# A change to a kernel

A Trainium2 kernel in raw Bass. Each change is traced through the code before it is run; then its result is given, and at the end why.

## The inputs

From the reference program:

~~~python
D_MODEL = 1024
BATCH = 1
SEQ = 1024
DEPTH = 1
DEC_BATCH = 8
DEC_SEQ = 4
PAST_LEN = 8192
PAGE_SIZE = 128
S5_WIDTH = D_MODEL // 4
S5_GROUP = 16
S5_GROUPS = S5_WIDTH // S5_GROUP
S5_STATE = 64
S5_DT_MIN = 1e-3
S5_DT_MAX = 1e-1
RW_WIDTH = D_MODEL // 2
RW_HEAD = 64
RW_HEADS = RW_WIDTH // RW_HEAD
RW_DECAY_LORA = 32
RW_AAA_LORA = 32
RW_GATE_LORA = 64
RW_COLS = 3 * RW_WIDTH + RW_DECAY_LORA + RW_AAA_LORA + RW_GATE_LORA
RW_SPLITS = (RW_WIDTH, 2 * RW_WIDTH, 3 * RW_WIDTH, 3 * RW_WIDTH + RW_DECAY_LORA,
             3 * RW_WIDTH + RW_DECAY_LORA + RW_AAA_LORA)
RW_GN_EPS = 1e-5 * RW_HEAD
HG_WIDTH = D_MODEL // 4
HG_HEAD = 64
HG_HEADS = HG_WIDTH // HG_HEAD
HG_CHUNK = 16
HG_GATE_FLOOR = 1e-30
N_BRANCH = 3
IN_COLS = S5_WIDTH + RW_COLS + 4 * HG_WIDTH + N_BRANCH * D_MODEL
D_FF = 256 * ((8 * D_MODEL // 3 + 255) // 256)
CONV_W = 3
RMS_EPS = 1e-6
F32 = jnp.float32
kernel_name = 'hybrid_s5_rwkv7_hgrn2_convffn_step'
~~~

The reference program's inputs, by name, type and shape:

~~~text
x_prompt: float32 [1, 1024, 1024]
x_sample: float32 [8, 4, 1024]
c_prompt: float32 [1, 1024]
c_sample: float32 [8, 1024]
state_s5: float32 [1, 8, 16, 64, 2]
state_rwkv_shift: float32 [1, 8, 1664]
state_rwkv: float32 [1, 8, 8, 64, 64]
state_hgrn: float32 [1, 8, 4, 64, 64]
state_ffn_conv: float32 [1, 8, 2, 5632]
w_ada: float32 [1, 1024, 6144]
b_ada: float32 [1, 6144]
g_mix: float32 [1, 1024]
g_ffn: float32 [1, 1024]
w_in: float32 [1, 1024, 6016]
s5_lambda_re: float32 [1, 16, 64]
s5_lambda_im: float32 [1, 16, 64]
s5_log_dt: float32 [1, 16]
s5_b_re: float32 [1, 16, 64, 16]
s5_b_im: float32 [1, 16, 64, 16]
s5_c_re: float32 [1, 16, 16, 64]
s5_c_im: float32 [1, 16, 16, 64]
s5_d: float32 [1, 256]
s5_w_glu: float32 [1, 256, 256]
s5_b_glu: float32 [1, 256]
rw_mu: float32 [1, 1664]
rw_w0: float32 [1, 512]
rw_w2: float32 [1, 32, 512]
rw_a0: float32 [1, 512]
rw_a2: float32 [1, 32, 512]
rw_g2: float32 [1, 64, 512]
rw_k_k: float32 [1, 512]
rw_k_a: float32 [1, 512]
rw_r_k: float32 [1, 8, 64]
rw_ln_w: float32 [1, 512]
rw_ln_b: float32 [1, 512]
hg_lb: float32 [1, 256]
hg_norm: float32 [1, 256]
w_lift_a: float32 [1, 256, 1024]
w_lift_b: float32 [1, 512, 1024]
w_lift_c: float32 [1, 256, 1024]
w_out: float32 [1, 1024, 1024]
w_up: float32 [1, 1024, 5632]
conv_w: float32 [1, 3, 5632]
conv_b: float32 [1, 5632]
w_down: float32 [1, 2816, 1024]
final_g: float32 [1024]
~~~

## The kernel

This version passes the check below. Parts that the changes do not touch are left out, as marked.

~~~python
import math
from contextlib import ExitStack
import concourse.bass as bass
from concourse import mybir
F32 = mybir.dt.float32
BF16 = mybir.dt.bfloat16
ALU = mybir.AluOpType
ACT = mybir.ActivationFunctionType
MUL, ADD, SUB, MAX = ALU.mult, ALU.add, ALU.subtract, ALU.max
P = 128
D = 1024
KT = D // P
# ... lines 13 to 79 left out
def trunk(nc, I, O):
# ... lines 81 to 83 left out
    with ctx:
# ... lines 85 to 92 left out
        ident = sb("ident", [P, P])
# ... lines 94 to 123 left out
        ps = ctx.enter_context(nc.psum_tensor("ps", [P, 8, 512], F32))
        pb = [ps[:, i, :] for i in range(8)]
# ... lines 126 to 130 left out
        def par(name, j=0, n=1, lo=0, hi=P):
            for t, rows in enumerate(ROWS):
                at = 0
                for nm, k in rows:
                    if nm == name:
                        return PAR[lo:hi, t, at + j:at + j + n]
# ... lines 137 to 239 left out
        index = {(k, c): i for i, (k, c, _) in enumerate(chunks)}
        signals = [0]
        for _, _, n in chunks:
# ... lines 243 to 278 left out
        def freed_by(i):
            k, c, _ = chunks[i]
# ... lines 281 to 289 left out
        for i, (k, c, _) in enumerate(chunks):
# ... lines 291 to 432 left out
        def down_t1(half, k0, k1):
            homes_ = (carve(21056, 2 * HT), carve(22640, HT), Yf[:, 7392:7392 + 2 * HT]), (carve(24220, 6 * HT),)
            for (lo, hi), home in zip(T1_PARTS[half], homes_[half]):
                if lo <= k0 and k1 <= hi:
                    return tiles(home)[:, k0 - lo:k1 - lo, :]
# ... lines 438 to 475 left out
        def _(sp):
# ... lines 477 to 486 left out
            def weights(i):
                k, c, _ = chunks[i]
# ... lines 489 to 542 left out
            for lo, hi, nm in ((0, 32, "rw_w2"), (32, 64, "rw_a2"), (64, 128, "rw_g2")):
                sp.dma_start(Lw[lo:hi, :], I[nm][0]).then_inc(sem("mixer_in"), 16)
# ... lines 545 to 575 left out
            for i in range(index[("out", 1)], len(chunks)):
                k, c, _ = chunks[i]
# ... lines 578 to 613 left out
        def _(pool):
# ... lines 615 to 620 left out
            for m in (ident[:], sel[:], cs32):
                step(pool.memset(m, 0.0))
            step(pool.affine_select(out=ident[:], in_=ident[:], compare_op=ALU.not_equal, fill=1.0, base=0,
# ... lines 624 to 751 left out
                    sub_set(n, 7)
                    w_step(S124[0][0], S124[0][1], AE[0], ADD)
                    w_step(S124[0][2], AE[1], S124[0][1], SUB)
                    pool.wait_ge(sem("gemm_done"), product(E - 1, 5))
                    w_step(S124[1][0], S124[1][1], AO[0], ADD)
                    fourth_input(4, E - 1, 6)
                    pool.wait_ge(sem("gemm_done"), product(E - 1, 7))
                    w_step(S124[1][2], AO[1], S124[1][1], SUB)
                pool.wait_ge(sem("gemm_done"), sub_product(n, 6, SUB_ORDER[-1]))
                if E == HALVES[1][0]:
                    for q in range(2):
                        pool.wait_ge(sem(f"x_put{q}"), 64)
                sub_set(n, 4)
                if E + 2 in (HALVES[0][1], HALVES[1][1]):
                    half = (HALVES[0][1], HALVES[1][1]).index(E + 2)
                    K, i = down_k(half), index[("down", (HALVES[half][0], 0))]
                    pool.wait_ge(sem(f"w_in{i % 2}"), loads[i])
                    pool.wait_ge(sem("gemm_done"), sub_product(n, 7, SUB_ORDER[-1]))
                    S1, S2, S4 = down_s(half, 0)
                    D11, D12, D21, D22 = down_blocks(half, 0)
                    d_step(half, 1, S1, D21, D22, ADD)
                    for k in range(K):
                        d_step(half, 2 + k, down_t1(half, k, k + 1), down_in(half, 0, 1, k, k + 1), down_in(half, 0, 0, k, k + 1), SUB)
                    pool.wait_ge(sem("gemm_done"), flat_product(E, 5))
                    d_step(half, 2 + K, S2, S1, D11, SUB)
                    d_step(half, 3 + K, D21, D11, D21, SUB)
                    if half:
                        pool.wait_ge(sem("gemm_done"), flat_product(E, 3))
                    d_step(half, 4 + K, S4, D12, S2, SUB)
                    if half:
                        continue
                    i = index[("up", E + 2)]
                    AE, AO = blocks(E + 2), blocks(E + 3)
                    pool.wait_ge(sem(f"w_in{i % 2}"), loads[i])
                    w_step(AE[2], AE[0], AE[2], SUB)
                    w_step(AO[2], AO[0], AO[2], SUB)
                    pool.wait_ge(sem("gemm_done"), down_product(0, 3, 2))
                    for A, S2 in zip((AE, AO), second_sums(n + 1)):
                        w_step(S2, A[3], A[2], SUB)
                    sub_set(n + 1, 6)
                    sub_set(n + 1, 7)
                    S2E, S2O = second_sums(n + 1)
                    w_step(S124[0][0], S2E, AE[0], ADD)
                    pool.wait_ge(sem("res_ev"), down_ev(0, 3, 7))
                    w_step(S124[0][2], AE[1], S2E, SUB)
                    w_step(S124[1][0], S2O, AO[0], ADD)
                    w_step(S124[1][2], AO[1], S2O, SUB)
                    continue
                i = index[("up", E + 2)]
                AE, AO = blocks(E + 2), blocks(E + 3)
                pool.wait_ge(sem(f"w_in{i % 2}"), loads[i])
                pool.wait_ge(sem("gemm_done"), sub_product(n, 7, SUB_ORDER[-1]))
                w_step(AE[2], AE[0], AE[2], SUB)
                w_step(AO[2], AO[0], AO[2], SUB)
                w_step(S124[0][1], AE[3], AE[2], SUB)
                w_step(S124[1][1], AO[3], AO[2], SUB)
                sub_set(n + 1, 6)
                pool.wait_ge(sem("gemm_done"), sub_product(n, 4, SUB_ORDER[-1]))
                sub_set(n + 1, 7)
                w_step(S124[0][0], S124[0][1], AE[0], ADD)
                pool.wait_ge(sem("gemm_done"), flat_product(E, 3))
                w_step(S124[0][2], AE[1], S124[0][1], SUB)
                pool.wait_ge(sem("gemm_done"), flat_product(O_, 5))
                w_step(S124[1][0], S124[1][1], AO[0], ADD)
                pool.wait_ge(sem("gemm_done"), flat_product(O_, 3))
                w_step(S124[1][2], AO[1], S124[1][1], SUB)
        @block.tensor
        def _(pe):
            readers = {}
            last_read = {}
            def take(*banks):
                for b in banks:
                    if b in last_read:
                        pe.wait_ge(sem(last_read[b][0]), last_read[b][1])
            def give(name, *banks):
                readers[name] = readers.get(name, 0) + 1
                for b in banks:
                    last_read[b] = (name, readers[name])
            def mm(out, lhsT, rhs, start=True, stop=True):
                return nc.tensor.matmul(out, lhsT, rhs, start=start, stop=stop, skip_group_check=True)
# ... lines 832 to 837 stand in the diff
                    b = ring[0] % 6
                    ring[0] += 1
                    take(b)
                    for k in range(nk):
                        m = mm(pb[b][:, 0:GW], w[:, k, c0:c0 + P], rhs(k)[:, gcol(g)], k == 0, k == nk - 1)
                    m.then_inc(sem("gemm_done"), 1)
                    give(reader, b)
            def arrived(i):
                pe.wait_ge(sem(arrival(i)), loads[i])
            def gates_part(c, n, k0, k1, b=None):
                b = 6 + n % 2 if b is None else b
                if k0 == 0:
                    arrived(index[("gate", c)])
                    take(b)
                w8 = wslot(index[("gate", c)], 0, 8, P * gate_tiles(c)[1])
                for k in range(k0, k1):
                    m = mm(pb[b][:, 0:GW], w8[:, k, P * (n // G):P * (n // G + 1)], hT[:, k, gcol(n % G)],
                           k == 0, k == KT - 1)
                if k1 == KT:
                    m.then_inc(sem("gemm_done"), 1)
                    give("gate_ev", b)
            pe.wait_ge(sem("consts_ready"), 2)
            pe.wait_ge(sem("c_in"), 32)
            for k in range(KT):
                m = turn(pb[7][:, NSEQ * k:NSEQ * (k + 1)], crow[0:NSEQ, P * k:P * (k + 1)])
            m.then_inc(sem("rows_turned"), 1)
            give("cs_ready", 7)
            def turn_x(*tiles):
                for i in tiles:
                    n = xrows(i)
                    pe.wait_ge(sem(f"x_in{i // 4 if i < 8 else 1}"), 64 if i < 4 else 80)
                    for half in range(2):
                        b = 2 * (i % 3) + half
                        take(b)
                        for q in range(4):
                            k = 4 * half + q
                            m = turn(pb[b][:, P * q:P * q + n], xrow(i)[:, P * k:P * (k + 1)])
                        m.then_inc(sem("x_turned"), 1)
                        give("x_ev", b)
            def ada_rows(c, b):
                i = index[("ada", c)]
                arrived(i)
                w = wslot(i, 0, 8, 512)
                take(b)
                for h in range(2):
                    for q in range(4):
                        m = mm(pb[b][32 * q:32 * q + 32, :], (cs32 if c < 8 else cs32b)[:, 4 * h + q, :], w[:, 4 * h + q, :], h == 0, h == 1)
                m.then_inc(sem("gemm_done"), 1)
                give("ada_ev", b)
            def ada_cols(c, b):
                pe.wait_ge(sem("ada_ev"), c + 1)
                row = adaT[:, c % 2, :] if c < 4 else adaT2[:, c % 2, :] if c < 8 else adaT3
                at = 4 * c if c < 4 else 0
                if c >= 4:
                    take(b)
                for q in range(4):
                    t = at + q
                    m = mm(pb[b][:, NSEQ * t:NSEQ * (t + 1)], row[:, P * q:P * (q + 1)], sel[:, :])
                m.then_inc(sem("ada_done"), 1)
                if c >= 4:
                    give("mod_rest", b)
            pe.wait_ge(sem("cs_ready"), 1)
            turn_x(0, 1, 2, 3, 4)
            ada_rows(0, 6)
            turn_x(5, 6, 7)
            ada_rows(1, 7)
            turn_x(8)
            pe.wait_ge(sem("consts_ready"), 4)
            take(4, 5)
            pe.wait_ge(sem("small_in"), 16 * N_SMALL)
            for t in range(3):
                m = turn(pb[4][:, P * t:P * (t + 1)], rows[:, t, :])
            m.then_inc(sem("rows_turned"), 1)
            give("par_ready", 4)
            for k in range(RT):
                turn(pb[5][:, NS * k:NS * (k + 1)], shrow[0:NS, P * k:P * (k + 1)])
            for ri in range(2):
                for j in range(NJ):
                    m = turn(pb[5][:, 128 + NS * (NJ * ri + j):128 + NS * (NJ * ri + j + 1)],
                             s5row[0:NS, 256 * j + ri:256 * (j + 1):2])
# ... lines 918 to 983 left out
            for q in range(4):
                m = rep4(7, slice(2 * q, 2 * q + 2), ident[:, 32 * q:32 * q + 32], par("s5_d", 0, 2))
# ... lines 986 to 1152 left out
            for j in range(4):
# ... lines 1154 to 1169 left out
                def gates(lo, hi):
                    for n in range(lo // KT, (hi - 1) // KT + 1):
                        gates_part(4 + 2 * j + n // 6, n % 6, max(lo - KT * n, 0), min(hi - KT * n, KT))
# ... lines 1173 to 1209 left out
                def values_b(bt):
                    take(0, 1)
                    for kind, src in ((0, Vp), (1, Bp)):
                        for c, par_, i, hp, sd in both(bt):
                            m = mm(pb[par_][sd, col64(4 * kind + i)], src[hp, c, :], idS[hp, :])
                    m.then_inc(sem("tk_done"), 1)
                    give("tk_ev", 0, 1)
                def x_turned(bt, b):
                    take(b, b + 1)
                    for c, par_, i, hp, sd in both(bt):
                        m = mm(pb[b + par_][hp, col64(i)], X[sd, pos(c), :], idS[sd, :])
                    m.then_inc(sem("tk_done"), 1)
                    give("tk_ev", b, b + 1)
                gates(0, 3)
                pe.wait_ge(sem("pads_ready"), 4 * j + 2)
                with_a_r(Bp, 0, 2)
                gates(3, 6)
                pe.wait_ge(sem("pads_ready"), 4 * j + 3)
                take(0, 1)
                for bt in range(2):
                    for c, par_, i, hp, sd in both(bt):
                        m = mm(pb[par_][sd, col64(c // 2)], Kp[hp, c, :], idS[hp, :])
                m.then_inc(sem("tk_done"), 1)
                give("tk_ev", 0, 1)
                gates(6, 8)
                with_a_r(Bp, 1, 4)
                gates(8, 11)
                pe.wait_ge(sem("la_ev"), 5 * j + 1)
                x_turned(0, 0)
                gates(11, 14)
                x_turned(1, 2)
                gates(14, 16)
                with_a_r(Kp, 0, 4)
                gates(16, 19)
                pe.wait_ge(sem("pads_ready"), 4 * j + 4)
                values_b(0)
                gates(19, 22)
                with_a_r(Kp, 1, 2)
                gates(22, 24)
                values_b(1)
                take(4, 5)
                for bt in range(2):
                    for c, par_, i, hp, sd in both(bt):
                        m = mm(pb[4 + bt][hp, col64(4 * par_ + i)], ARp[hp, c, 0, :], idS[hp, :])
                m.then_inc(sem("tk_done"), 1)
                give("tk_ev", 4, 5)
                def yy(l, s):
                    pe.wait_ge(sem("lt_ready"), level_at(j, l, s))
                    if l > 1:
                        pe.wait_ge(sem("zx_ev"), 8 * j + 2 * (l - 2) + s + 1)
                    take(2 * s, 2 * s + 1)
                    for c, par_, i, hp, sd in both(s):
                        m = mm(pb[2 * s + par_][hp, col64(i)], LT[sd, lane(c), :], X[sd, pos(c), :])
                    m.then_inc(sem("yy_done"), 1)
                    give("yy_ev", 2 * s, 2 * s + 1)
                def zt_ready(l, s):
                    pe.wait_ge(sem("yy_ev"), level_at(j, l, s))
                    if l == 1:
                        pe.wait_ge(sem("tk_ev"), 6 * j + 2 + s)
                    else:
                        pe.wait_ge(sem("zt_ev"), level_at(j, l - 1, s))
                def zx(l, s):
                    zt_ready(l, s)
                    take(2 * s, 2 * s + 1)
                    for c, par_, i, hp, sd in both(s):
                        m = mm(pb[2 * s + par_][sd, col64(4 + i)], XT[hp, lane(c), :], Yb[hp, lane(c), :])
                    m.then_inc(sem("zx_done"), 1)
                    give("zx_ev", 2 * s, 2 * s + 1)
                def xt_turned(l, s):
                    pe.wait_ge(sem("zx_ev"), 8 * j + 2 * (l - 1) + s + 1)
                    take(4, 5)
                    for c, par_, i, hp, sd in both(s):
                        m = mm(pb[4 + par_][hp, col64(4 * s + i)], X[sd, pos(c), :], idS[sd, :])
                    m.then_inc(sem("zt_done"), 1)
                    give("zt_ev", 4, 5)
                def zt(l, s):
                    zt_ready(l, s)
                    take(4 + s)
                    for c, par_, i, hp, sd in both(s):
                        m = mm(pb[4 + s][hp, col64(4 * par_ + i)], Yb[hp, lane(c), :], XT[hp, lane(c), :])
# ... lines 1290 to 1300 stand in the diff
                m.then_inc(sem("wy_done"), 1)
                give("wy_ev", 6, 7)
                for l in range(1, last):
                    for s in range(2):
                        zx(l, s)
                        k = 3 * KT + 3 * (2 * (l - 1) + s)
                        gates(k, k + 3)
                        yy(l + 1, s)
                        xt_turned(l, s)
                gates(48, 52)
                zt(last, 0)
                zt(last, 1)
                pe.wait_ge(sem("cs_ready"), 2)
                ada_rows(8 + j, 7)
                pe.wait_ge(sem("tk_ev"), 6 * (j + 1))
                for s in range(2):
                    pe.wait_ge(sem("zt_ev"), level_at(j, last, s))
                    if s == 0:
                        take(0, 1)
                    for c, par_, i, hp, sd in both(s):
                        m = mm(pb[par_][sd, col64(c // 2)], XT[hp, lane(c), :], LTm[hp, lane(c), :])
                    if s:
                        m.then_inc(sem("wy_done"), 1)
                        give("wy_ev", 0, 1)
                    else:
                        take(2, 3)
                        pe.wait_ge(sem("wy_ev"), 2 * j + 1)
                    for c, par_, i, hp, sd in both(s):
                        m = mm(pb[2 + par_][sd, col64(c // 2)], XT[hp, lane(c), :], W0[hp, pos(c), :])
                m.then_inc(sem("wy_done"), 1)
                give("u0_ev", 2, 3)
                take(4, 5)
                for s in range(2):
                    for c, par_, i, hp, sd in both(s):
                        mm(pb[4 + par_][hp, col64(c // 2)], Kt_[sd, pos(c), :], vb(c, 0)[sd, :], c < 2, False)
                pe.wait_ge(sem("wy_ev"), 2 * (j + 1))
                take(0, 1)
                gates(52, 54)
                for s in range(2):
                    for c, par_, i, hp, sd in both(s):
                        m = mm(pb[par_][hp, col64(c // 2)], YT[sd, pos(c), :], vb(c, 1)[sd, :])
                m.then_inc(sem("gm_done"), 1)
                give("gm_ev", 0, 1)
                pe.wait_ge(sem("u0_ev"), j + 1)
                for s in range(2):
                    for c, par_, i, hp, sd in both(s):
                        m = mm(pb[4 + par_][hp, col64(c // 2)], vb(c, 1)[sd, :], U0[sd, pos(c), :], False, False)
                m.then_inc(sem("gm_done"), 1)
                readers["s_ready"] = 16 * j + 15
                give("s_ready", 4, 5)
                def quads(c):
                    for x in (c, c + 1):
                        for hh in range(2):
                            yield x, x % 2, half_of(hh), side(x, hh)
                def y_part(c):
                    for x, par_, hp, sd in quads(c):
                        mm(pb[2 + par_][hp, col64(x // 2)], vb(x, 0)[sd, :], KA[sd, lane(x), 1, :], c == 0, False)
                    for x, par_, hp, sd in quads(c):
                        m = mm(pb[2 + par_][hp, col64(x // 2)], U0[sd, pos(x), :], LA[sd, lane(x), 1, :], False, False)
                    return m
                def ar_part(s):
                    for c, par_, i, hp, sd in both(s):
                        m = mm(pb[par_][hp, col64(c // 2)], YT[sd, pos(c), :], LA[sd, lane(c), 1, :])
                    return m
                def y_carried(c):
                    return heads(lambda hp: mm(pb[2 + c % 2][hp, col64(c // 2)], Sb[hp, c - 1, :], ARp[hp, c, 1, :], False, True))
                gt1 = pb[1][:, 320:320 + P].rearrange("p (a t) -> p a t", a=2)
                take(2, 3)
                for c in range(0, 8, 2):
# ... lines 1370 to 1375 stand in the diff
                    heads(lambda hp: mm(pb[4 + par_][hp, col64(i)], Gm[hp, pos(c), :], Sb[hp, c - 1, :], False, True))\
                        .then_inc(sem("ds_done"), 1)
                    if c == 1:
                        y_part(8)
                        y_part(10)
                    elif c == 2:
                        y_part(12)
                        y_part(14).then_inc(sem("y_part"), 1)
                    elif c == 3:
                        take(0, 1)
                        ar_part(0)
                    elif c == 4:
                        ar_part(1).then_inc(sem("gm_done"), 1)
                        readers["ar_ready"] = 4 * j + 3
                        give("ar_ready", 0, 1)
                    elif c == 5:
                        ada_cols(8 + j, 7)
                    elif c < 9:
                        gates(48 + c, 49 + c if c < 8 else 58)
                    else:
                        if c == 9:
                            pe.wait_ge(sem("y_part"), j + 1)
                            pe.wait_ge(sem("ar_ready"), 4 * (j + 1))
                        y_carried(2 * c - 17)
                        y_carried(2 * c - 16)
                    if c == 9:
                        take(0)
                        for x, src in enumerate((Vp, Bp, Kp)):
                            m = heads(lambda hp: mm(pb[0][hp, 64 * x:64 * x + 64], src[hp, 16, :], idS[hp, :]))
                        m.then_inc(sem("dec_done"), 1)
                        give("dec_copied", 0)
                    elif c == 10 or c == 11:
                        if c == 10:
                            take(1)
                        x, src = c - 10, (Bp, Kp)[c - 10]
                        heads(lambda hp: mm(pb[1][hp, P * x:P * (x + 1)], src[hp, 16, :],
                                            ARp[hp, 16, :, :].rearrange("p a b -> p (a b)")))
                        if c == 11:
                            heads(lambda hp: mm(pb[1][hp, 2 * P:2 * P + 64], ARp[hp, 16, 0, :], Bp[hp, 16, :]))\
                                .then_inc(sem("dec_done"), 1)
                            give("dec_made", 1)
                    elif c > 11:
                        for n in range(2 * c - 24, 2 * c - 22):
                            ts_ = slice(LS * n, LS * (n + 1))
                            m = heads(lambda hp: mm(gt1[hp, :, ts_], Sin[hp, n, :], ARp[hp, 16, :, ts_]))
                        if c == 15:
                            m.then_inc(sem("dec_done"), 1)
                            give("dec_made", 1)
                y_carried(15).then_inc(sem("ry_done"), 1)
                give("ry_ev", 2, 3)
                gates(58, 60)
                pe.wait_ge(sem("dec_made"), 4 * j + 1)
                take(5)
                heads(lambda hp: mm(pb[5][hp, 0:64], dLT[hp, :], dX[hp, :])).then_inc(sem("dec_done"), 1)
                give("dec_copied", 5)
                gates(60, 62)
                pe.wait_ge(sem("dec_made"), 4 * j + 2)
                take(0)
                def dg(hp):
                    mm(pb[0][hp, 0:64], GTs[hp, 0, :], idS[hp, :], True, False)
                    return mm(pb[0][hp, 0:64], dLK[hp, 1, 0, :], dT[hp, 0, :], False, True)
                heads(dg).then_inc(sem("dec_done"), 1)
                give("dec_copied", 0)
                pe.wait_ge(sem("dec_copied"), 3 * j + 2)
                take(1)
                heads(lambda hp: mm(pb[1][hp, 0:64], dYb[hp, :], dXT[hp, :])).then_inc(sem("dec_done"), 1)
                give("dec_made", 1)
                gates(62, 64)
                pe.wait_ge(sem("dec_made"), 4 * j + 3)
                pe.wait_ge(sem("dec_copied"), 3 * j + 3)
                take(4)
                heads(lambda hp: mm(pb[4][hp, 0:64], dXT[hp, :], dLTm[hp, :])).then_inc(sem("dec_done"), 1)
                give("dec_made", 4)
                gates(64, 66)
                pe.wait_ge(sem("dec_made"), 4 * j + 4)
                take(5)
                def dds(hp):
                    mm(pb[5][hp, :], dT[hp, 1, :], Um[hp, :, :].rearrange("p a b -> p (a b)"), True, False)
                    return mm(pb[5][hp, :], dT[hp, 2, :], Vm[hp, :, :].rearrange("p a b -> p (a b)"), False, True)
                heads(dds).then_inc(sem("dds_done"), 1)
# ... lines 1456 to 1825 left out
        def _(act):
# ... lines 1827 to 2057 left out
                act.wait_ge(sem("dec_done"), 7 * j + 1)
                copy(dT[:].rearrange("p a b -> p (a b)"), pb[0][:, 0:192]).then_inc(sem("dec_copied"), 1)
                act.wait_ge(sem("dec_done"), 7 * j + 4)
                copy(dYb, pb[5][:, 0:64]).then_inc(sem("dec_copied"), 1)
                act.wait_ge(sem("dec_done"), 7 * j + 5)
                copy(dLTm, pb[0][:, 0:64]).then_inc(sem("dec_copied"), 1)
# ... lines 2064 to 2286 left out
        def _(dve):
# ... lines 2288 to 2316 left out
            for i in range(XQ):
                n = xrows(i)
                step(v.tensor_scalar(dgr[0:n, i, :], ident[0:n, :], xrs[0:n, i:i + 1], None, MUL), "dg_ready")
# ... lines 2320 to 2662 left out
            for j in range(4):
# ... lines 2664 to 2693 left out
                for _ in range(3):
# ... lines 2695 to 2750 left out
                dve.wait_ge(sem("dec_done"), 7 * j + 3)
# ... lines 2752 to 2766 left out
                dve.wait_ge(sem("dec_copied"), 3 * j + 1)
                step(tt(Vm[:], over(dT[:, 0, :]), seqs, MUL))
                dve.wait_ge(sem("dec_done"), 7 * j + 6)
                step(tt(dXT, pb[1][:, 0:64], dXT, ADD), "dec_made")
                dve.wait_ge(sem("dec_done"), 7 * j + 7)
# ... lines 2772 to 2793 left out
            def four_sums(blocks_, S, lo, hi, name="s_sums"):
                A11, A12, A21, A22 = blocks_
                S1, S2, S4 = S
                for o, a, b, op in ((S1, A21, A22, ADD), (S2, S1, A11, SUB), (A21, A11, A21, SUB), (S4, A12, S2, SUB))[lo:hi]:
                    step(tt(o, a, b, op), name)
            def out_sums(r, lo, hi):
                i = index[("out", r // 2)]
                dve.wait_ge(sem(f"w_in{i % 2}"), loads[i])
                four_sums(out_blocks(r), SM[r % 2], lo, hi)
# ... lines 2803 to 2828 left out
            def sums(r, lo, hi):
                i = index[("up", 2 * (r // 2))]
                dve.wait_ge(sem(f"w_in{i % 2}"), loads[i])
                four_sums(blocks(r), S124[r % 2], lo, hi)
            def down_sums(half, c, lo, hi):
                i = index[("down", (HALVES[half][0], c))]
                dve.wait_ge(sem(f"w_in{i % 2}"), loads[i])
                four_sums(down_blocks(half, c), down_s(half, c), lo, hi, "dn_sums")
# ... lines 2837 to 3113 left out
    I = dict(zip(_INS, args[:len(_INS)]))
# ... lines 3115 to 3144 left out
~~~

## The check

Each version is built for the chip and then run in the instruction-level simulator with its race detector on. The run must end, and the outputs must be finite and agree with the reference within bounds. A version can fail by a data race, a semaphore race, a deadlock, NaN or inf, wrong values, a read of memory that it has not written, or a refusal by the build. The simulator fills memory that was never written with NaN and refuses most reads of bytes that still belong to an earlier tile.

## Change 1, to the kernel above

~~~diff
--- before.py
+++ after.py
@@ -832,6 +832,9 @@
             def turn(out, in_):
                 n = in_.shape[0]
                 return nc.tensor.transpose(out, in_, ident[0:n, 0:n])
+            def busy(b, n, lo=0):
+                for _ in range(n):
+                    mm(pb[b][:, lo:lo + P], ident[:], ident[:])
             ring = [0]
             def gemm(w, c0, nk, rhs, reader):
                 for g in range(G):
@@ -1290,11 +1293,14 @@
                     m.then_inc(sem("zt_done"), 1)
                     give("zt_ev", 4 + s)
                 last = LEVELS - 1
+                take(7)
+                busy(7, 6)
                 yy(1, 0)
                 yy(1, 1)
+                take(6, 7)
+                busy(6, 4)
                 pe.wait_ge(sem("la_ev"), 5 * (j + 1))
                 pe.wait_ge(sem("tk_ev"), 6 * j + 5)
-                take(6, 7)
                 for s in range(2):
                     for c, par_, i, hp, sd in both(s):
                         m = mm(pb[6 + par_][hp, col64(c // 2)], KA[sd, lane(c), 0, :], vb(c, 0)[sd, :])
@@ -1370,6 +1376,8 @@
                     y_part(c)
                 for c in range(1, 16):
                     par_, i = c % 2, c // 2
+                    if c > 9:
+                        busy(0, 2, 384)
                     pe.wait_ge(sem("s_ready"), 16 * j + c)
                     if c == 1:
                         pe.wait_ge(sem("gm_ev"), j + 1)
~~~

### Trace

1. The hunks.
- Hunk 1 defines `busy(b, n, lo=0)`: n matmuls `mm(pb[b][:, lo:lo + P], ident[:], ident[:])` with start and stop true, writing 128 fp32 columns on 128 partitions, with no increment.
- Hunk 2 adds `take(7)` and `busy(7, 6)` before `yy(1, 0)`, moves `take(6, 7)` above the `la_ev` and `tk_ev` waits, and adds `busy(6, 4)`.
- Hunk 3 adds `busy(0, 2, 384)` for c = 10..15, writing bank 0, columns 384:512, with no `take`.

2. Operands. `ident = sb("ident", [P, P])` is in SBUF, and the output is fp32 PSUM within one bank. `rep4(7, ..., ident[:, 32 * q:32 * q + 32], par("s5_d", 0, 2))` appears to hand ident slices to PE matmuls already; `rep4` itself is left out. Pool writes ident by `memset` and `affine_select`, and PE has waited on `consts_ready` 2 and 4 long before loop j. The product is the identity, which is finite.

3. `busy(7, 6)`. Who last uses bank 7? `gates_part` uses `b = 6 + n % 2`. `gates(16, 19)`, `gates(19, 22)` and `gates(22, 24)` have n = 2, so bank 6, and the group closes at k1 = 8. `gates(8, 11)` to `gates(14, 16)` have n = 1, so bank 7, which closes with `give("gate_ev", 7)`. `take(7)` waits for that reader. No group is open in bank 7, so clearing its written-bits destroys nothing.

4. `busy(6, 4)`. `take(6, 7)` waits on `gate_ev` for n = 2 in bank 6, then columns 0:128 are overwritten. The wy matmuls follow with start true into `pb[6 + par_]`. The Trainium skill, "TensorE: Matmul & The Clock Gate", states that matmuls start and end in program order. The page "PSUM — Partial Sum Buffer" also warns about different row tiles sharing a bank, and here a full-array write precedes partial-row writes. How the detector treats that pair is not decided by the printed lines, so it stays a possible fault only.

5. Can the earlier `take(6, 7)` hang? It moves past two waits only, with no PE instruction between them in the old code. All waits precede the same matmuls, apart from the four busy ones. No cycle arises.

6. Hunk 3: the users of bank 0 in the c loop.
- c = 3: `take(0, 1)`, `ar_part(0)`.
- c = 4: `give("ar_ready", 0, 1)`.
- c = 9: `take(0)`, then matmuls into `pb[0][hp, 64 * x:64 * x + 64]` for x = 0..2, columns 0:192, then `m.then_inc(sem("dec_done"), 1)` and `give("dec_copied", 0)`.

7. Count of `dec_done` per j: c = 9, c = 11, c = 15, bank 5, `dg`, bank 1, bank 4. That is 7, which matches `7 * j`. The c = 9 increment is therefore number 7j + 1: 1 for j = 0, 15 for j = 2, 22 for j = 3.

8. The reader. ACT runs `act.wait_ge(sem("dec_done"), 7 * j + 1)` and then `copy(dT[:]..., pb[0][:, 0:192]).then_inc(sem("dec_copied"), 1)`. This reads bank 0 on all 128 partitions, so all four quadrants. It is released by the last PE instruction of trip c = 9.

9. Is `busy(0, 2, 384)` at c = 10 ordered against that copy? For j = 0 it is the very next PE instruction after the increment, and it stands above `pe.wait_ge(sem("s_ready"), 16 * j + c)`.
- Busy after the copy would need a wait on `dec_copied` ≥ 3j + 1. No wait at all lies between the increment and the busy.
- Copy after busy would need ACT to wait on a later PE increment. The copy's own wait is 7j + 1, issued before the busy. ACT's earlier lines are left out.
- For c = 11..15, the printed PE waits are `s_ready` and `take(1)` at c = 10, which resolves to `ar_ready`. Neither names `dec_copied`.
- The first PE wait on it is `take(0)` before `dg`, after the loop.

Twelve matmuls per j thus write bank 0 around ACT's read, in each of the four trips of j.

10. Do disjoint columns (384:512 against 0:192) save it? The Trainium skill, "PSUM — Partial Sum Buffer", states that two engines on one bank and quadrant collide even at disjoint columns, and that guarding must be by bank. The bank and all quadrants coincide here, so this is a bank conflict.

11. Does the start flag corrupt bank 0? It clears bits, not data. The c = 9 matmuls are single groups, and `dg` opens with `True`. The accumulations in banks 2 to 5 lie in other banks. Values would survive without the collision.

12. Weighing. Steps 2, 3, 5 and 11 close. Step 4 leaves a possible row-tile conflict, which would be of the same class. The unordered pair of step 9 is structural and first arises at j = 0, c = 10. The forecast is a PSUM bank conflict between `busy(0, 2, 384)` and ACT's copy into `dT`.

Verdict before the run: it fails with a data race (chance of passing: 17 in 100).

### Result

The version failed with a data race.

~~~text
PsumBankConflict: PSUM bank conflict (core 0): Activation READ(ps) and the earlier PE WRITE(ps) both use PSUM bank 0, partitions 0-31, and nothing orders them: the earlier instruction is PE instruction #3009 and engine Activation is only synchronized with PE instructions through #3007.
Prior Instruction I-4900 :  PE Matmult out=[dt.float32@ps_set+384:[[4096, 128], [1, 128]]] in=[dt.float32@ident_set:[[128, 128], [1, 128]], dt.float32@ident_set:[[128, 128], [1, 128]]] start_tensor_calc=True stop_tensor_calc=True tile_size=(128, 128) tile_position=(0, 0) 
Current Instruction I-13645 : ACT Activation wait:S[dec_done]>=1 out=[dt.float32@arena_set+21284:[[28000, 128], [1, 192]]] in=[dt.float32@ps_set:[[4096, 128], [1, 192]], 0, 1, 0] func=ActivationFunctionType.Copy  update:S[dec_copied]++1
~~~

## Trying a fix

Step 9 of the trace found this fault: PE #3009 is a `busy(0, 2, 384)` matmul, and Activation's `dec_done` >= 1 read of `pb[0][:, 0:192]` is ordered only through #3007. The write needs `take(0)`, which resolves to `dec_copied` >= 3j + 1.

~~~diff
--- before.py
+++ after.py
@@ -1378,4 +1378,5 @@
                     par_, i = c % 2, c // 2
                     if c > 9:
+                        take(0)
                         busy(0, 2, 384)
                     pe.wait_ge(sem("s_ready"), 16 * j + c)
~~~

`take(0)` puts every late `busy` after the copy into `dT`. The new risk is a deadlock if that copy needed later PE work, but Activation's order reached only #3007, before the `busy`, so none is expected at j = 0. Later trips likely match. The next `dec_copied` increment waits for `dec_done` 7j + 4, after the loop. The other added `busy` calls follow takes, though later trips have not been simulated. Chance of passing: 87 in 100.

The patched version passed the check.

The run confirms that `take(0)` orders the late `busy` matmuls and that no trip of j deadlocks. "Later trips likely match" guessed at ACT's left-out lines; the pass covers those trips in the simulator, and the patched version was not run on a chip. The patch cures the fault and keeps every added matmul, but gives up overlap of that filler with the copy into `dT`. One `take(0)` at c = 10 would do, since the later ones wait for the same count.

## Why change 1 failed

The rule comes from the Trainium skill, "PSUM — Partial Sum Buffer": two engines on one bank and quadrant collide even at disjoint columns. In the kernel before the change, the next PE write to bank 0 after trip c = 9 was `dg`, behind its own `take(0)`.

A chip would be harmed when the accesses overlap, with a `PSUM_COLLISION` error and, in most cases, wrong data read into `dT`.

The trace in hindsight. Steps 9 and 10 decided it, and both hold. The count of 7 increments per j, the values 1, 15 and 22, and the twelve matmuls per j all recount correctly.

Step 9 left ACT's earlier lines open; for j = 0 the message closes that. Step 2 guessed at the unprinted `rep4`, but the build accepted `ident` as both operands. Step 4's possible row-tile conflict at `busy(6, 4)` stands unchanged in the patched version, so the checker does not object; that pass settles nothing about the chip.

To carry over. When matmuls are added to a PSUM bank, find that bank's last `give` and its reader's wait, and check that PE waits for that reader first or that the reader's wait covers the new matmuls; unused columns in the same bank and quadrant give no protection. If the bank holds an open accumulation group, also check the new matmuls' start flag.
